# A change to a kernel

A Trainium2 kernel in raw Bass. Each change is traced through the code before it is run; then its result is given, and at the end why.

## The inputs

From the reference program:

~~~python
D_MODEL = 1024
BATCH = 1
SEQ = 1024
DEPTH = 1
A_HEADS = 4
A_QK_DIM = 64
A_WIDTH = A_HEADS * 2 * A_QK_DIM
Q_BLOCK = 128
N_BUCKETS = 32
MAX_DISTANCE = 128
B_HEADS = 4
B_HEAD_DIM = 64
B_WIDTH = B_HEADS * B_HEAD_DIM
B_DECAY_LORA = 64
B_AAA_LORA = 64
B_GATE_LORA = 128
B_LNX_EPS = 64e-5
C_GROUPS = 4
C_GROUP_DIM = 64
C_WIDTH = C_GROUPS * C_GROUP_DIM
CHUNK = 128
A_COLS = 3 * A_WIDTH
B_COLS = 3 * B_WIDTH + B_DECAY_LORA + B_AAA_LORA + B_GATE_LORA
C_COLS = 2 * C_WIDTH
IN_COLS = A_COLS + B_COLS + C_COLS
MIX_WIDTH = A_WIDTH + B_WIDTH + C_WIDTH
N_EXPERTS = 64
TOP_K = 8
N_GROUPS = 8
TOPK_GROUPS = 4
EXPERTS_PER_GROUP = N_EXPERTS // N_GROUPS
D_EXPERT = 256
D_SHARED = 256
ROUTED_SCALE = 2.5
EXPERT_BLOCK = 256
RMS_EPS = 1e-6
kernel_name = 'hybrid_diffattn_rwkv7_gmlp_moe_block'
~~~

The reference program's inputs, by name, type and shape:

~~~text
x: float32 [1, 1024, 1024]
c: float32 [1, 1024]
w_ada: float32 [1, 1024, 6144]
b_ada: float32 [1, 6144]
norm_pre_mix: float32 [1, 1024]
norm_post_mix: float32 [1, 1024]
norm_pre_ffn: float32 [1, 1024]
norm_post_ffn: float32 [1, 1024]
w_in: float32 [1, 1024, 3072]
w_out: float32 [1, 1024, 1024]
rel_bias_table: float32 [32, 4]
diff_lambda: float32 [1, 4, 64]
diff_subln: float32 [1, 128]
rwkv_mu: float32 [1, 1024]
rwkv_w0: float32 [1, 256]
rwkv_w2: float32 [1, 64, 256]
rwkv_a0: float32 [1, 256]
rwkv_a2: float32 [1, 64, 256]
rwkv_g2: float32 [1, 128, 256]
rwkv_k_k: float32 [1, 256]
rwkv_k_a: float32 [1, 256]
rwkv_r_k: float32 [1, 4, 64]
rwkv_lnx_g: float32 [1, 256]
rwkv_lnx_b: float32 [1, 256]
gmlp_ln_g: float32 [1, 256]
gmlp_ln_b: float32 [1, 256]
gmlp_w_s: float32 [1, 4, 128, 128]
gmlp_b_s: float32 [1, 4, 128]
router_w: float32 [1, 1024, 64]
router_bias: float32 [1, 64]
exp_w1: float32 [1, 64, 1024, 256]
exp_w3: float32 [1, 64, 1024, 256]
exp_w2: float32 [1, 64, 256, 1024]
shared_w1: float32 [1, 1024, 256]
shared_w3: float32 [1, 1024, 256]
shared_w2: float32 [1, 256, 1024]
~~~

## The kernel

This version passes the check below. Parts that the changes do not touch are left out, as marked.

~~~python
import concourse.bass as bass
from concourse import mybir
from contextlib import ExitStack
import math
import numpy as np
F32 = mybir.dt.float32
F32R = mybir.dt.float32r
ALU = mybir.AluOpType
ACT = mybir.ActivationFunctionType
AX = mybir.AxisListType
P = 128
D = 1024
S = 1024
NT = S // P
# ... lines 15 to 31 left out
class Steps:
    def __init__(self, eng, sem):
        self.eng, self.sem, self.n = eng, sem, 0
# ... lines 35 to 38 left out
    def restart(self):
        self.eng.sem_inc(self.sem, 1)
        self.eng.sem_clear(self.sem)
        self.n = 0
def project(nc, io, dr, keep):
# ... lines 44 to 50 left out
    with ExitStack() as ctx:
        sb = lambda n, s, dt=F32: ctx.enter_context(nc.sbuf_tensor(n, s, dt))
        spent = keep["spent"]
        def sem(n):
            spent.append(ctx.enter_context(nc.semaphore(n)))
            return spent[-1]
        hT = [sb(f"hT_{n}", [P, KC, S], F32R) for n in ("high", "low")]
        hT_at = (nc.sbuf_base + 31) // 32 * 32 - 2 * KC * S * 4
        w_at = hT_at + 2 * KC * S * 4
# ... lines 60 to 72 left out
        bank = [ctx.enter_context(nc.psum_tensor(f"pbank{n}", [P, BANK], F32)) for n in range(8)]
# ... lines 74 to 100 left out
        x_rstd, xn_ready, x_mm, hT_high, hT_low = sem("x_rstd"), [sem(f"xn_ready{b}") for b in range(2)], sem("x_mm"), sem("hT_high_done"), sem("hT_low_done")
# ... lines 102 to 114 left out
        block = ctx.enter_context(nc.Block())
        @block.sync
        def _(sp):
# ... lines 118 to 146 left out
            sp.wait_ge(x_mm, 2 * KC)
# ... lines 148 to 166 left out
            for h in range(AH):
                src = bass.AP(by_dist.tensor, h * P * 3 * P + P - 1, [[3 * P - 1, P], [1, 2 * P]])
# ... lines 169 to 175 left out
        def _(pool):
# ... lines 177 to 189 left out
            pool.wait_ge(x_mm, KC)
# ... lines 191 to 200 left out
        def _(act):
# ... lines 202 to 205 left out
            def split(g, i):
                act.wait_ge(w_in[g % 2][i], g // 2 * 16 + 16)
                act.copy(w_high[g % 2][:, pieces[i], :], w_raw[g % 2][:, pieces[i], :]).then_inc(high_done, 1)
# ... lines 209 to 215 left out
            for i in range(4):
                split(0, i)
# ... lines 218 to 223 left out
            for b in range(2):
                for k in range(KC):
                    if b == 0:
                        act.wait_ge(mod_ready, 1 + k // 4)
                    act.wait_ge(x_mm, b * KC + k + 1)
# ... lines 229 to 239 left out
            def evacuate(u):
# ... lines 241 to 245 left out
                if g == Z:
                    act.copy(z[:, n, :], src[:]).then_inc(proj_read, 1)
                elif g == V:
# ... lines 249 to 254 left out
                    act.copy(keep["v"][:, n, :], src[:]).then_inc(proj_read, 1)
                else:
# ... lines 257 to 263 left out
                    else:
                        act.copy(dst, src[:]).then_inc(proj_read, 1)
            for u in range(6 * UNITS):
                g, n = u // UNITS, u % UNITS
                if n % 2 == 1 and g < 5:
                    if g >= 1 and n == 1:
                        act.wait_ge(proj_mm, g * UNITS)
                    split(g + 1, n // 2)
# ... lines 272 to 282 left out
        def _(dve):
            step = Steps(dve, dve_step)
            tt, ts, stt = dve.tensor_tensor, dve.tensor_scalar, dve.scalar_tensor_tensor
# ... lines 286 to 294 left out
            step.then(ts(e_col[:], e_col[:], 1.0, None, ALU.add))
            step.then(dve.reciprocal(e_col[:], e_col[:]))
            step.then(tt(cond[:], c, e_col[:], ALU.mult))
            def ada_add(part, k, src):
                a = acc[part % 2][:]
                if k == 0:
                    q = ts(a, src, cond[:, 0:1], None, ALU.mult)
# ... lines 302 to 305 left out
            def ada_first_add(n, cs, k):
                a, src = acc[0][:, cs], ada_first[k][:, cs]
                dve.wait_ge(ada_in[n][k], 16)
                if k == 0:
                    q = ts(a, src, cond[:, 0:1], None, ALU.mult)
# ... lines 311 to 331 left out
            for b in range(2):
                for k in range(KC):
                    if b == 0 and k == KC - 1:
                        dve.wait_ge(x_rstd, 2)
                        for t in range(4, NT):
                            ts(x[t], x[t], xs[:, 2, t:t + 1], None, ALU.mult).then_inc(xn_ready[1], 1)
# ... lines 338 to 342 left out
                    else:
                        step.then(ts(zt[:], h_bank(b, k)[:], scale[:, k:k + 1], shift[:, k:k + 1], ALU.mult, ALU.add))
# ... lines 345 to 349 left out
            def gelu_arg(t):
                dve.wait_ge(proj_read, t + 1)
                step.then(tt(zt[:], z[:, t, :], z[:, t, :], ALU.mult))
                step.then(ts(zt[:], zt[:], GELU_3, GELU_1, ALU.mult, ALU.add))
                step.then(tt(zt[:], zt[:], z[:, t, :], ALU.mult))
                ts(zt[:], zt[:], -80.0, None, ALU.max).then_inc(arg_ready, 1)
            def gelu(t):
                v = z[:, t, CW:2 * CW]
                dve.wait_ge(e_ready, t + 1)
                step.then(ts(zt[:], zt[:], 1.0, None, ALU.add))
# ... lines 360 to 362 left out
                step.then(ts(st[:, 1:2], st[:, 0:1], -1.0 / CW, None, ALU.mult))
                ts(v, v, st[:, 1:2], None, ALU.add).then_inc(var_in, 1)
# ... lines 365 to 417 left out
            def bias_of(h):
                dve.wait_ge(bias_mm, h + 1)
                step.then(dve.tensor_copy(st[:, 0:1], ps_s[:, 0:1]))
                ts(bias_rows[:, h, :], ps_s[:, 0:3 * P], st[:, 0:1], None, ALU.subtract).then_inc(bias_rows_ready, 1)
# ... lines 422 to 434 left out
        def _(pe):
# ... lines 436 to 449 left out
            def transpose_x(b, k):
# ... lines 451 to 455 left out
                q.then_inc(x_mm, 1)
# ... lines 457 to 535 left out
def attend(nc, io, dr, keep):
    with ExitStack() as ctx:
        sb = lambda n, s: ctx.enter_context(nc.sbuf_tensor(n, s, F32))
        cleared, keep["spent"] = keep["spent"], []
        spent = keep["spent"]
        def sem(n):
            spent.append(ctx.enter_context(nc.semaphore(n)))
            return spent[-1]
# ... lines 544 to 546 left out
        p = [[sb(f"p{b}{m}", [P, (S, S // 2)[b]]) for m in range(2)] for b in range(2)]
        attn = [sb(f"attn{b}", [P, (S, S // 2)[b]]) for b in range(2)]
# ... lines 549 to 552 left out
        ps_long = ctx.enter_context(nc.psum_tensor("ps_long", [P, 2, S], F32))
        ps_short = ctx.enter_context(nc.psum_tensor("ps_short", [P, 2, S // 2], F32))
        ps_s = (ps_long, ps_short)
        ps_t, ps_o = (ctx.enter_context(nc.psum_tensor(n, [P, BANK], F32)) for n in ("ps_attnT", "ps_o"))
# ... lines 557 to 567 left out
        block = ctx.enter_context(nc.Block())
# ... lines 569 to 586 left out
        def _(act):
# ... lines 588 to 598 left out
            def copy_half(i, x):
# ... lines 600 to 603 left out
                act.copy(aT[i % 2][:, a:z, :], ps_t[:, 0:(z - a) * P].rearrange("p (a n) -> p a n", n=P)).then_inc(t_read, 1)
# ... lines 605 to 624 left out
        def _(dve):
            step = Steps(dve, dve_step)
            tt, ts, stt = dve.tensor_tensor, dve.tensor_scalar, dve.scalar_tensor_tensor
# ... lines 628 to 639 left out
            def lambdas():
# ... lines 641 to 645 left out
                step.then(ts(gain[:], gain[:], 1.0 - LAMBDA_INIT, None, ALU.mult))
                dve.wait_ge(lam_exp, 1)
                step.then(tt(lam[:, 0:1], lam[:, 3:4], lam[:, 2:3], ALU.subtract))
                step.then(ts(lam[:, 0:1], lam[:, 0:1], -LAMBDA_INIT, None, ALU.add))
# ... lines 650 to 712 left out
class Chunk:
    def __init__(self, sb, j):
# ... lines 715 to 725 left out
        self.ys, self.yq, self.yo = f("y", BW), f("y_sq", BW), f("y_out", BW)
# ... lines 727 to 737 left out
def rwkv(nc, io, dr, keep):
    HALF = math.exp(-0.5)
    with ExitStack() as ctx:
        sb = lambda n, s: ctx.enter_context(nc.sbuf_tensor(n, s, F32))
        cleared, keep["spent"] = keep["spent"], []
        spent = keep["spent"]
        def sem(n):
            spent.append(ctx.enter_context(nc.semaphore(n)))
            return spent[-1]
        bank = [ctx.enter_context(nc.psum_tensor(f"bank{n}", [P, BANK], F32)) for n in range(8)]
# ... lines 748 to 763 left out
        y_out = [sem(f"y_out{j}") for j in range(2)]
# ... lines 765 to 772 left out
        ta_mm, taT_ready, U_mm, U_ready, state_mm, state_ready, Y_mm, y_copy, y_var, y_rstd, y_ready = (sem(n) for n in (
            "ta_mm", "taT_ready", "U_mm", "U_ready", "state_mm", "state_ready", "Y_mm", "y_copy", "y_var", "y_rstd", "y_ready"))
# ... lines 775 to 791 left out
        at_mm = lambda c, k, e: (c * 7 + k) * 2 + e + 1
# ... lines 793 to 797 left out
        block = ctx.enter_context(nc.Block())
        @block.sync
        def _(sp):
            sp.wait_ge(keep["rwkv_in"], 16 * 14)
            sp.sem_inc(ready, 1)
            def store(c):
                sp.wait_ge(y_ready, c + 1)
                sp.dma_start(dr["ymix"][c * P:(c + 1) * P, AW:AW + BW], chunk[c % 2].yo[:]).then_inc(y_out[c % 2], 16)
# ... lines 806 to 808 left out
            for t in range(2):
                sp.wait_ge(y_out[t], 16)
# ... lines 811 to 814 left out
            for j in range(2):
                sp.wait_ge(y_out[j], 16 * NT // 2)
        @block.gpsimd
        def _(pool):
# ... lines 819 to 832 left out
            def bonus_value(c):
                w = chunk[c % 2]
                pool.wait_ge(bonus, c + 1)
                if c >= 2:
                    pool.wait_ge(y_ready, c - 1)
# ... lines 838 to 849 left out
        def _(act):
# ... lines 851 to 856 left out
            def copy_pow(c, k, e):
                dst = (pow2, pow4, pow8, None, pow2, pow4)[k]
                act.wait_ge(inv_mm, at_mm(c, k, e))
                if k in (2, 5):
                    q = act.copy(dst[:, e, 0], copies(e)[:, 0:2 * SUB].rearrange("p (h n) -> p h n", h=2))
                else:
                    q = act.copy(dst[:, e], copies(e)[:, 0:4 * SUB].rearrange("p (a h n) -> p a h n", a=2, h=2))
                if k == 4:
                    q = act.copy(rhs_half(chunk[c % 2], e), rhs_sums(e))
                q.then_inc(inv_copy, 1)
            def copy_taT(c):
                act.wait_ge(ta_mm, c + 1)
                act.copy(chunk[c % 2].taT[:], pair(bank[7][:, 2 * P:4 * P])).then_inc(taT_ready, 1)
# ... lines 870 to 882 left out
            def copy_ops(c):
                w = chunk[c % 2]
                act.wait_ge(ops_mm, c + 1)
                act.copy(arT_of[c % 3][:], bank[4][:].rearrange("p (a b n) -> p a b n", a=2, b=2))
                act.copy(w.bkT[:], bank[5][:].rearrange("p (a b n) -> p a b n", a=2, b=2)).then_inc(opsT_ready, 1)
            def copy_y(c):
                act.wait_ge(Y_mm, c + 1)
                if c >= 2:
                    act.wait_ge(y_ready, c - 1)
                act.copy(chunk[c % 2].ys[:], bank[7][:, 0:BW]).then_inc(y_copy, 1)
# ... lines 893 to 900 left out
            def new_state(c, u):
# ... lines 902 to 906 left out
                for e in range(2):
                    q = act.copy(new[half(e), :, e, :], Sx[(i + 1) % 2][half(e)])
# ... lines 909 to 914 left out
            def lr_sigmoid(c):
                act.wait_ge(lr_args, c + 1)
                act.copy(chunk[c % 2].lr[:, 0:64], mixed[c][:, 3 * BW + 64:3 * BW + 128])
                sigmoid(chunk[c % 2].lr[:, 64:256], lr_sig)
            def copy_lrT(c):
                act.wait_ge(lr_mm, c + 1)
                act.copy(chunk[c % 2].lrT[:], bank[6][:, 0:2 * P]).then_inc(lrT_ready, 1)
            def copy_gate(c):
                act.wait_ge(lora_mm, c + 1)
                if c >= 6:
                    act.wait_ge(y_ready, c - 5)
                act.copy(gate[c % 6][:], bank[7][:, 0:BW]).then_inc(g_ready, 1)
            def copy_X(c):
# ... lines 928 to 930 left out
                act.copy(chunk[c % 2].rhs[:, 1, :], bank[7][:, BW:2 * BW]).then_inc(X_ready, 1)
# ... lines 932 to 989 left out
        def _(dve):
            step = Steps(dve, dve_step)
            tt, ts, stt = dve.tensor_tensor, dve.tensor_scalar, dve.scalar_tensor_tensor
# ... lines 993 to 998 left out
            dve.sem_inc(state_ready, 1)
            dve.wait_ge(ready, 1)
            def add(c, k, e):
                w = chunk[c % 2]
                dst, src = (w.inv[:, heads(e), :], sums(e)) if k < 4 else (rhs_half(w, e), rhs_sums(e))
                dve.wait_ge(inv_mm, at_mm(c, k, e))
                tt(dst, dst, src, ALU.add).then_inc(inv_add, 1)
            def lr_arguments(c):
# ... lines 1007 to 1009 left out
                ts(w.lr[:, 64:128], p[:, 3 * BW:3 * BW + 64], 2.0, -80.0, ALU.mult, ALU.max)
                ts(w.lr[:, 128:256], p[:, 3 * BW + 128:], -80.0, None, ALU.max).then_inc(lr_args, 1)
# ... lines 1012 to 1015 left out
            def wa_argument(c):
# ... lines 1017 to 1019 left out
                ts(w.wa[:], w.wa[:], -80.0, None, ALU.max).then_inc(wa_ready, 1)
# ... lines 1021 to 1025 left out
            def kk_sum(c):
# ... lines 1027 to 1029 left out
                ts(s[:, 0, :], s[:, 0, :], 1e-24, None, ALU.max).then_inc(kk_ss, 1)
# ... lines 1031 to 1100 left out
            def y_final(c):
# ... lines 1102 to 1106 left out
                if c >= 2:
                    dve.wait_ge(y_out[c % 2], c // 2 * 16)
                tt(w.yo[:], w.ys[:], w.vb[:], ALU.add).then_inc(y_ready, 1)
# ... lines 1110 to 1366 left out
                    Y(c - 1)
                if here(c + 2):
                    transpose_lr(c + 2)
                if here(c + 1):
                    grams(c + 1)
                if here(c + 2):
                    lora(c + 2)
                if here(c):
                    inverse(c, 5, 1)
                    inverse(c, 6, 0)
                if here(c + 1):
                    A(c + 1)
                    X(c + 1)
                if here(c):
                    inverse(c, 6, 1)
E, F, TOP_K, NG, TOPK_GROUPS = 64, 256, 8, 8, 4
EG = E // NG
# ... lines 1384 to 1390 stand in the diff
W_OUT_AT, RWKV_AT, BIAS_AT = 191 * 1024, 171 * 1024, 202 * 1024
SLOTS_AT = 20640
XG_AT = [118944, 118944 + 4352, 165536, 165536 + 4352]
LISTS = S // P
DROP = -3.0e38
class RouteLane:
    def __init__(self, sb, bank, j):
        f = lambda n, *s: sb(f"{n}{j}", [P, *s])
        self.t0, self.t1, self.p0, self.p1 = bank[4 * j:4 * j + 4]
        self.ym, self.x, self.x2, self.h2, self.ysh = (f(n, D) for n in ("ymix_tile", "x_in", "x2_tile", "h2_tile", "y_shared"))
        self.yT = None if j == 0 else f("ymixT", KC, P)
        self.h2T = f("h2T", KC, P)
        self.sq = f("squares", D) if j == 0 else None
        self.h2T_high = None if j == 0 else sb("h2T_high1", [P, KC, P], F32R)
        self.st = f("norm_stats", 8)
        self.sc, self.bi, self.cand, self.left, self.sel, self.rw = (f(n, E) for n in (
            "scores", "biased", "candidates", "left", "selected", "route_w"))
# ... lines 1408 to 1410 left out
        self.dest = sb(f"list_dest{j}", [P, TOP_K], mybir.dt.int32)
        self.sg, self.acts, self.aT = f("sh_sig", F), f("sh_act", F), f("sh_actT", FC, P)
def norm_route_experts(nc, io, dr, keep, out):
    with ExitStack() as ctx:
        ends = {}
        def sb(n, s, dt=F32):
            made = ctx.enter_context(nc.sbuf_tensor(n, s, dt))
            ends[n] = nc.sbuf_base
            return made
        sem = lambda n: ctx.enter_context(nc.semaphore(n))
        cleared = keep["spent"]
        banks = ctx.enter_context(nc.psum_tensor("rbank", [P, 8, BANK], F32))
        bank = [banks[:, n, :] for n in range(8)]
        ident, upper, w_out, seen, tab, lists = (keep[n] for n in ("ident", "upper", "w_out", "seen", "tab", "list_ids"))
# ... lines 1425 to 1431 left out
        ones, strict, before = sb("ones", [P, P]), sb("strict", [P, P]), sb("group_before", [P, NG, NG])
# ... lines 1433 to 1447 left out
        thr, iota_b, slot_step, iota_c, empty = sb("thresholds", [E, 8]), sb("iota_b", [P, NB]), sb("slot_step", [E, P]), sb("iota_c", [P, 1]), sb("empty_row", [P, 1])
        cnt, more, nblk, end, ind, nbc = sb("counts", [E, 1]), sb("more", [E, 8]), sb("n_blocks", [E, 1]), sb("end", [E, 1]), sb("ended", [E, NB]), sb("nbc", [E, P])
        row_f, row, list_rows = sb("list_row_f", [P, 1]), sb("list_row", [P, 1], mybir.dt.int32), sb("list_rows", [P, P])
        ps_a, ps_b, ps_c = lane[0].t0, lane[0].t1, lane[1].t0
# ... lines 1452 to 1455 left out
        ym_in, acc_out, idx, idx_ready = keep["ym_in"], keep["acc_out"], keep["idx"], keep["idx_ready"]
        yT_high, yT_low, wo_high, wo_low, ws_high, ws_low, h2T_cast, h2T_low = (sem(n) for n in (
            "r_yT_high", "r_yT_low", "r_wo_high", "r_wo_low", "r_ws_high", "r_ws_low", "r_h2T_high", "r_h2T_low"))
        half_mm, yT_mm, proj_mm, up_mm, hT_mm, pos_mm, route_mm, aT_mm, down_mm = (sem(n) for n in (
# ... lines 1460 to 1464 left out
        sched_mm, sched_sums, sched_ends, row_ready, rows_in, rows_T, tab_done = (sem(n) for n in (
            "s_mm", "s_sums", "s_ends", "s_row_ready", "s_rows_in", "s_rows_T", "s_tab"))
        wt_done, first_in = sem("r_weights"), sem("s_first_in")
        first = sb("first_list", [P, 1])
        w13_in, xg_in = keep["w13_in"], keep["xg_in"]
        keep["x2_out"], keep["tab_done"], keep["rbank"] = x2_out, tab_done, banks
        stage = experts(nc, io, dr, keep, out, ctx)
# ... lines 1472 to 1478 left out
        PIECES = [(which, slice(half * KC // 2, (half + 1) * KC // 2)) for which in range(2) for half in range(2)]
        block = ctx.enter_context(nc.Block())
        @block.sync
        def _(sp):
# ... lines 1483 to 1500 left out
            sp.dma_start(dr["h2"][S:S + P, 0:D], lane[0].ysh[:]).then_inc(zero_out, 16)
            sp.dma_start(dr["h2"][S:S + P, D:], lane[0].ysh[:, 0:E]).then_inc(zero_out, 16)
            sp.dma_start(dr["acc"][S:S + P, :], lane[0].ysh[:]).then_inc(zero_out, 16)
            sp.dma_start(dr["lists"], io["c_lists"]).then_inc(lists_in, 16)
            for r in range(-1, NT + 2):
# ... lines 1506 to 1509 left out
                if r == NT:
                    for j in range(2):
                        sp.wait_ge(lists_out[j], nth(NT) * TOP_K)
                    sp.dma_start(first[:], dr["lists"][0:1, :].rearrange("r p -> p r")).then_inc(first_in, 16)
# ... lines 1514 to 1538 left out
        def _(pool):
# ... lines 1540 to 1544 left out
            for t in range(NT):
                w = lane[t % 2]
                pool.wait_ge(pos_done, t + 1)
                for n in range(TOP_K):
                    pool.indirect_dma_start(flat, bass.IndirectOffsetOnAxis(ap=w.dest[:, n:n + 1], axis=0), ids[:, t:t + 1], None).then_inc(lists_out[t % 2], 16)
# ... lines 1550 to 1554 left out
            pool.indirect_dma_start(list_rows[:], None, dr["lists"], bass.IndirectOffsetOnAxis(ap=row[:], axis=0)).then_inc(rows_in, 16)
# ... lines 1556 to 1561 left out
            for n in range(4):
                pool.wait_ge(idx_ready, n + 1)
                pool.indirect_dma_start(keep["xg"][n][:], None, dr["h2"], bass.IndirectOffsetOnAxis(ap=idx[n][:, 1:2], axis=0),
                                         bounds_check=S - 1, oob_is_err=False).then_inc(xg_in[n], 16)
            stage["gpsimd"](pool)
        @block.scalar
        def _(act):
# ... lines 1569 to 1571 left out
            def y_cast(t):
                w, high = lane[t % 2], y_parts(t)[0]
                act.wait_ge(yT_mm, t + 1)
                act.copy(high[:, 0:4, :], k4(w.t0[:]))
                act.copy(high[:, 4:8, :], k4(w.t1[:])).then_inc(yT_high, 1)
# ... lines 1577 to 1593 left out
            def h_copy(t):
                w = lane[t % 2]
                act.wait_ge(hT_mm, t + 1)
                if t >= 2:
                    act.wait_ge(up_mm, t - 1)
                act.copy(w.h2T[:, 0:4, :], k4(w.t0[:]))
                act.copy(w.h2T[:, 4:8, :], k4(w.t1[:])).then_inc(h2T_done, 1)
            def h_cast(t):
                act.wait_ge(h2T_done, t + 1)
                act.copy(h2T_s[t % 2][0][:], lane[t % 2].h2T[:]).then_inc(h2T_cast, 1)
# ... lines 1604 to 1613 left out
            def shared_out(t):
# ... lines 1615 to 1619 left out
                for n, src in enumerate((w.p0, w.p1)):
                    act.wait_ge(down_mm, 2 * t + n + 1)
                    act.copy(w.ysh[:, n * BANK:(n + 1) * BANK], src[:]).then_inc(ysh_done, 1)
            def split_first():
                act.wait_ge(w13_in[0], 64)
                for which, k in PIECES:
                    act.copy(stage["w13_s"][0][0][:, which, k], stage["w13"][:, 0, which, k]).then_inc(stage["w_high"], 1)
            y_cast(0)
            for k in range(KC):
                act.copy(w_out_s[0][:, k, :], w_out[:, k, :]).then_inc(wo_high, 1)
            y_cast(1)
            for r in range(-1, NT - 2):
# ... lines 1632 to 1645 left out
                if r == 0:
                    act.wait_ge(weights_in, 16 * 4)
                    for which, k in PIECES:
                        act.copy(ws13_s[0][:, which, k], ws13[:, which, k]).then_inc(ws_high, 1)
# ... lines 1650 to 1672 left out
        def _(dve):
            step = Steps(dve, dve_step)
            tt, ts, stt = dve.tensor_tensor, dve.tensor_scalar, dve.scalar_tensor_tensor
# ... lines 1676 to 1713 left out
            def shared_arg(t):
                w = lane[t % 2]
                dve.wait_ge(up_mm, t + 1)
                ts(w.sg[:], w.p1[:, 0:F], -80.0, None, ALU.max).then_inc(arg_done, 1)
# ... lines 1718 to 1730 left out
            def logits(t):
                w = lane[t % 2]
                dve.wait_ge(route_mm, t + 1)
                ts(w.sc[:], w.t1[:, 0:E], -80.0, None, ALU.max).then_inc(logit_done, 1)
            def score_groups(t):
                w = lane[t % 2]
                dve.wait_ge(exp_done, t + 1)
                step.then(ts(w.sc[:], w.sc[:], 1.0, None, ALU.add))
# ... lines 1739 to 1744 left out
            def choose(t):
# ... lines 1746 to 1752 left out
                step.then(ts(w.gr[:], w.gr[:], TOPK_GROUPS - 0.5, None, ALU.is_lt))
                step.then(ts(w.gs[:], w.gr[:], -NEG, NEG, ALU.mult, ALU.add))
# ... lines 1755 to 1760 left out
                ts(w.sel[:], w.left[:], DROP, None, ALU.is_equal).then_inc(sel_done, 1)
            def weigh(t):
# ... lines 1763 to 1766 left out
                step.then(ts(w.ws[:, 1:2], w.ws[:, 0:1], 1e-20, None, ALU.add))
# ... lines 1768 to 1770 left out
                ts(w.wt[:], w.rw[:], w.ws[:, 2:3], ROUTED_SCALE, ALU.mult, ALU.mult).then_inc(wt_done, 1)
            def places(t):
# ... lines 1773 to 1778 left out
                step.then(dve.max(w.top[:], w.left[:]))
                step.then(tt(seen[:], seen[:], w.sel[:], ALU.add))
                ts(w.dest[:], w.top[:], -1.0, None, ALU.add).then_inc(pos_done, 1)
            def block_counts():
                dve.wait_ge(sched_mm, 1)
                step.then(dve.tensor_copy(cnt[:], ps_a[0:E, 0:1]))
                step.then(ts(more[:], thr[:], cnt[:], None, ALU.is_lt))
                step.then(dve.tensor_reduce(nblk[:], more[:], AX.X, ALU.add))
                dve.tensor_copy(nbc[:], nblk[:].to_broadcast([E, P])).then_inc(sched_sums, 1)
            def block_ends():
                dve.wait_ge(sched_mm, 2)
                step.then(dve.tensor_copy(end[:], ps_b[0:E, 0:1]))
                ts(ind[:], iota_b[0:E, :], end[:], None, ALU.is_ge).then_inc(sched_ends, 1)
            def block_rows():
                dve.wait_ge(sched_mm, 3)
                step.then(stt(row_f[:], ps_b[:, 2 * E:2 * E + 1], float(LISTS), iota_c[:], ALU.mult, ALU.add))
                step.then(tt(row_f[:], row_f[:], ps_b[:, 2 * E + 1:2 * E + 2], ALU.subtract))
                ts(row[:], row_f[:], float(E * LISTS), None, ALU.min).then_inc(row_ready, 1)
# ... lines 1797 to 1804 stand in the diff
                step.then(dve.tensor_copy(lists[:, 0:P], ps_c[:, 0:P]))
                for j in range(1, 4):
                    dve.tensor_copy(idx[j][:, 1:2], lists[:, j:j + 1]).then_inc(idx_ready, 1)
            def first_row():
                dve.wait_ge(first_in, 16)
                dve.tensor_copy(idx[0][:, 1:2], first[:]).then_inc(idx_ready, 1)
            def split_first(pieces):
                for n in pieces:
                    which, k = PIECES[n]
                    dve.wait_ge(stage["w_high"], n + 1)
                    tt(stage["w13_s"][0][1][:, which, k], stage["w13"][:, 0, which, k], stage["w13_s"][0][0][:, which, k],
                       ALU.subtract).then_inc(stage["w_low"], 1)
            y_rest(0)
            for k in range(KC):
                dve.wait_ge(wo_high, k + 1)
                tt(w_out_s[1][:, k, :], w_out[:, k, :], w_out_s[0][:, k, :], ALU.subtract).then_inc(wo_low, 1)
            y_rest(1)
            for r in range(-1, NT - 2):
# ... lines 1823 to 1842 left out
                if r == 0:
                    for n, (which, k) in enumerate(PIECES):
                        dve.wait_ge(ws_high, n + 1)
                        tt(ws13_s[1][:, which, k], ws13[:, which, k], ws13_s[0][:, which, k], ALU.subtract).then_inc(ws_low, 1)
# ... lines 1847 to 1893 left out
        def _(pe):
# ... lines 1895 to 1938 left out
            def up(t, steps):
# ... lines 1940 to 1952 left out
                if steps[-1] == KC - 1:
                    q.then_inc(up_mm, 1)
# ... lines 1955 to 2028 left out
            mm(ps_b[0:E, 0:1], upper[0:E, 0:E], nblk[:], start=True, stop=True).then_inc(sched_mm, 1)
            up(NT - 1, range(4, KC))
            pe.wait_ge(sched_ends, 1)
            mm(ps_b[:, E:2 * E], nbc[:], upper[0:E, 0:E], start=True, stop=True)
            mm(ps_a[:, 0:NB], ones[0:E, :], ind[:], start=True, stop=True)
            mm(ps_b[:, 2 * E:2 * E + 1], ind[:, 0:P], ones[0:E, 0:1], start=True, stop=True)
            mm(ps_b[:, 2 * E + 1:2 * E + 2], ind[:, 0:P], nblk[:], start=True, stop=True)
            mm(ps_a[:, NB:2 * NB], slot_step[:], ind[:], start=True, stop=True).then_inc(sched_mm, 1)
# ... lines 2037 to 2043 left out
def experts(nc, io, dr, keep, out, ctx):
    DE = D + E
    sem = lambda n: ctx.enter_context(nc.semaphore(n))
    ident, tab, lists, tab_done, x2_out = keep["ident"], keep["tab"], keep["list_ids"], keep["tab_done"], keep["x2_out"]
# ... lines 2048 to 2052 left out
    idx, xg, acc_out = keep["idx"], keep["xg"], keep["acc_out"]
# ... lines 2054 to 2059 left out
    small = xg23 + 2 * row + 5 * D * 4
    w13_at = W_OUT_AT - P * 4
    xT = [at("xT_high", [P, KC, P], y1_at + D * 4, F32R), at("xT_low", [P, KC, P], small - D * 4, F32R)]
    w13_s = [[at(f"w13_{n}0", [P, 2, KC, F], w13_at + j * 4 * D * 4, F32R) for j, n in enumerate(("high", "low"))],
             [at("w13_high1", [P, 2, KC, F], half1, F32R), at("w13_low1", [P, 2, KC, F], xg23 + 2 * row, F32R)]]
    y = [at("y_rows0", [P, D], half1 + 4 * D * 4), at("y_rows1", [P, D], y1_at)]
    assert half1 + 5 * D * 4 <= xg23
    aT_s = [at("actT_high", [P, FC, P], w13_at + 8 * D * 4, F32R), keep["actT_low"]]
    wslot = [at(f"slot_w{j}", [P, 1], small + j * 32) for j in range(4)]
    assert small + 4 * 32 <= w13_at and w13_at + 8 * D * 4 + FC * P * 4 < 224 * 1024
    banks = keep["rbank"]
    k8 = lambda x: x.rearrange("p b (k n) -> p (b k) n", k=KC // 2)
    ps_x, ps_y, ps_h = banks[:, 0:2, :], banks[:, 2:4, :], banks[:, 4, :]
    ps_a = banks[:, 5, 0:FC * P].rearrange("p (k n) -> p k n", k=FC)
    list_turns = lists[:, 0:NB // 4 * 4].rearrange("p (n c) -> p c n", c=4)
    held = sem("held")
    w13_in, w2_in = keep["w13_in"], keep["w2_in"]
    w13_ready, w2_ready = sem("w13_ready"), sem("w2_ready")
# ... lines 2078 to 2086 stand in the diff
    acc_post = [nc.alloc_sbuf_tensor_at(f"acc_post{t}", [P, D], F32, offset=W_OUT_AT + t * D * 4) for t in range(NT)]
    squares = [nc.alloc_sbuf_tensor_at(f"acc_squares{n}", [P, D], F32, offset=half1 + n * D * 4) for n in range(2)]
# ... lines 2089 to 2095 stand in the diff
        return eng.value_load(tab[0:1, bass.ds(n, 1)], min_val=0, max_val=E - 1)
    def slot_of(eng, n):
        return eng.value_load(tab[0:1, bass.ds(n + NB, 1)], min_val=0, max_val=SLOTS - 1)
    def sync(sp):
        def load(e, s, turn, after):
            if after is not None:
                sp.wait_ge(w_low, sp.value_load(tab[0:1, bass.ds(after + ENDS4, 1)], min_val=4, max_val=4 * BLOCKS))
            if after is not None or s >= PREFETCHED:
                load_up(sp, io, keep, e, s)
            if after is not None or s:
                before = (s - 1) % SLOTS
                sp.wait_ge(w2_in[before], turn * 32 + (32 if s else 0))
                sp.sem_inc(w2_ready, 1)
            if after is not None:
                sp.wait_ge(d_low, sp.value_load(tab[0:1, bass.ds(after + ENDS, 1)], min_val=1, max_val=BLOCKS))
            if after is not None or s >= PREFETCHED:
                load_down(sp, io, keep, e, s)
            sp.wait_ge(w13_in[s], turn * 64 + 64)
            sp.sem_inc(w13_ready, 1)
        for s in range(SLOTS):
            load(s, s, 0, None)
        sp.wait_ge(tab_done, 1)
        with sp.Fori(1, E // SLOTS) as i:
            for s in range(SLOTS):
                load(i * SLOTS + s, s, i, i * SLOTS + s - SLOTS)
        sp.wait_ge(w2_in[SLOTS - 1], E // SLOTS * 32)
        sp.sem_inc(w2_ready, 1)
        for half in range(2):
            sp.wait_ge(w_low, sp.value_load(tab[0:1, ENDS4 + E - SLOTS + 1 + half:ENDS4 + E - SLOTS + 2 + half], min_val=4, max_val=4 * BLOCKS))
            for t in range(4 * half, 4 * half + 4):
# ... lines 2126 to 2132 stand in the diff
            sp.wait_ge(sums, t + 1)
            sp.dma_start(out[0][t * P:(t + 1) * P, :], x2[t]).then_inc(outs, 16)
        sp.wait_ge(outs, 16 * NT)
# ... lines 2136 to 2179 stand in the diff
        def silu(n):
            act.wait_ge(up_mm, n + 1)
            act.activation(sg[:], ps_h[:, 0:F], ACT.Silu).then_inc(silu_done, 1)
        def y_copy(n, j):
# ... lines 2184 to 2208 stand in the diff
        act.wait_ge(w_low, (nb + 3) // 4 * 16 + 8)
        for t in range(NT):
            act.wait_ge(acc_in[t], 16)
            f_after.then(act.activation(squares[t % 2][:], acc_tile[t][:], ACT.Square, accum_out=f_st[:, t, 0:1]))
            f_after.then(act.activation(f_st[:, t, 1:2], f_st[:, t, 0:1], ACT.Ln, scale=1.0 / D, bias=keep["eps"][:, 0:1]))
            act.activation(f_st[:, t, 2:3], f_st[:, t, 1:2], ACT.Exp, scale=-0.5).then_inc(f_rstd, 1)
    def vector(dve):
# ... lines 2216 to 2225 stand in the diff
                                  ALU.subtract).then_inc(w_low, 2)
# ... lines 2227 to 2234 stand in the diff
            dve.wait_ge(x_copied, n + 1)
            dve.tensor_tensor(xT[1][:], k8(ps_x), xT[0][:], ALU.subtract).then_inc(x_low, 1)
        def activate(n, j):
            dve.wait_ge(silu_done, n + 1)
# ... lines 2239 to 2256 stand in the diff
        dve.wait_ge(keep["post_in"], 16)
        def times_post(t):
            dve.wait_ge(acc_in[t], 16)
            dve.tensor_tensor(acc_post[t][:], acc_tile[t][:], post[:], ALU.mult).then_inc(posted, 1)
        times_post(0)
        for t in range(NT):
            if t + 1 < NT:
                times_post(t + 1)
            dve.wait_ge(keep["x2_in"][t // 4], 64)
            dve.wait_ge(posted, t + 1)
            dve.wait_ge(f_rstd, t + 1)
            dve.scalar_tensor_tensor(x2[t], acc_post[t][:], f_st[:, t, 2:3], x2[t], ALU.mult, ALU.add).then_inc(sums, 1)
    def tensor(pe):
        pe.wait_ge(tab_done, 1)
        nb = n_blocks(pe)
        pe.sem_inc(dn_mm, 1)
        def x_transpose(n, j, turn):
            pe.wait_ge(xg_in[j], turn * 16 + 16)
            for k in range(KC):
                q = pe.transpose(ps_x[:, k // 4, (k % 4) * P:(k % 4 + 1) * P], xg[j][:, 0:D].rearrange("p (c k) -> p k c", k=KC)[:, k, :], ident[:])
            q.then_inc(x_mm, 1)
        def up(n, par):
            pe.wait_ge(x_copied, n + 1)
            pe.wait_ge(w_high, n * 4 + 4)
            up_pass(n, par, 0, 0)
            pe.wait_ge(w_low, n * 4 + 4)
            up_pass(n, par, 0, 1)
            pe.wait_ge(x_low, n + 1)
            up_pass(n, par, 1, 0).then_inc(up_mm, 1)
        def up_pass(n, par, a, z):
            for k in range(KC):
                q = pe.matmul(ps_h.rearrange("p (a n) -> p a n", a=2), xT[a][:, k, :], w13_s[par][z][:, :, k, :],
                              start=(k + a + z == 0), stop=(k == KC - 1 and a == 1))
            return q
        def down(n):
            pe.wait_ge(y_ready, n + 1)
            pe.wait_ge(d_high, n + 1)
            down_pass(0, 0)
            pe.wait_ge(aT_ready, n + 1)
            down_pass(1, 0)
            pe.wait_ge(d_low, n + 1)
            down_pass(0, 1).then_inc(dn_mm, 1)
# ... lines 2299 to 2305 left out
        pe.wait_ge(idx_ready, 4)
        up(0, 0)
        x_transpose(1, 1, 0)
        with pe.Fori(0, TURNS) as i:
            with pe.If(nb > i * 4):
                for j in range(4):
                    b = i * 4 + j
                    pe.wait_ge(act_ready, b + 1)
                    for k in range(FC):
                        q = pe.transpose(ps_a[:, k, :], sg[:].rearrange("p (c k) -> p k c", k=FC)[:, k, :], ident[:])
                    q.then_inc(at_mm, 1)
# ... lines 2317 to 2321 left out
def load_up(eng, io, keep, e, s):
    w13 = keep["w_experts"][:, s, 0:2 * KC * F].rearrange("p (a k f) -> p a k f", a=2, k=KC)
    for which, name in enumerate(("exp_w1", "exp_w3")):
        view = io[name][0].rearrange("e (p k) f -> e p k f", p=P)[bass.ds(e, 1)].squeeze(0)
        for half in range(2):
            k = slice(half * KC // 2, (half + 1) * KC // 2)
            eng.dma_start(w13[:, which, k], view[:, k, :]).then_inc(keep["w13_in"][s], 16)
def load_down(eng, io, keep, e, s):
    w2 = keep["w_experts"][:, s, 2 * KC * F:].rearrange("p (k d) -> p k d", k=FC)
    view = io["exp_w2"][0].rearrange("e (p k) d -> e p k d", p=P)[bass.ds(e, 1)].squeeze(0)
    for half in range(FC):
        eng.dma_start(w2[:, half], view[:, half, :]).then_inc(keep["w2_in"][s], 16)
def t5_buckets(n):
    exact = N_BUCKETS // 2
    nf = np.maximum(n, 1).astype(np.float32)
    large = exact + (np.log(nf / exact) / math.log(MAX_DISTANCE / exact) * (N_BUCKETS - exact)).astype(np.int32)
    return np.where(n < exact, n, np.minimum(large, N_BUCKETS - 1))
def constants():
# ... lines 2340 to 2349 left out
    return {
# ... lines 2351 to 2359 left out
        "c_thresholds": f(np.broadcast_to([-1] + [P * n for n in range(1, S // P)], (E, 8))),
        "c_iota_b": f(np.arange(NB)[None, :]),
# ... lines 2362 to 2365 left out
        "c_empty": f(S + np.arange(P)[:, None]),
        "c_lists": f(np.broadcast_to(S + np.arange(P)[None, :], (E * LISTS + 1, P))),
        "c_list_at": f(np.arange(E)[None, :] * S + 1),
        "c_halves": f(-math.exp(-0.5) * np.concatenate([s < SUB, s >= SUB], 1)),
    }
def build(nc, io, out, dr):
    with ExitStack() as ctx:
        sb = lambda n, s: ctx.enter_context(nc.sbuf_tensor(n, s, F32))
        w2_high = ctx.enter_context(nc.sbuf_tensor("w2_high", [P, FC, D], F32R))
        keep = {"spent": [], "w2_high": w2_high, "ident": sb("ident", [P, P])}
        keep["upper_at"] = nc.sbuf_base
        keep["upper"] = sb("upper", [P, P])
        keep["eps"] = sb("eps", [P, 4])
        with ExitStack() as qkv:
            for n, s in (("qT", [P, AH, S]), ("kT", [P, AH, S]), ("v", [P, NT, AW])):
                keep[n] = qkv.enter_context(nc.sbuf_tensor(n, s, F32))
            keep["bias"] = nc.alloc_sbuf_tensor_at("bias", [P, AH, 2 * P], F32, offset=BIAS_AT)
            project(nc, io, dr, keep)
            keep["rwkv_in"] = ctx.enter_context(nc.semaphore("rwkv_in"))
            at, keep["rwkv"] = RWKV_AT, {}
            for n, s in (("wa0", [P, 2 * BW]), ("k_k", [P, BW]), ("k_a", [P, BW]), ("r_k", [P, BW]), ("lnx_g", [P, BW]),
                         ("lnx_b", [P, BW]), ("wa2", [P, 2 * BW]), ("g2", [P, BW]), ("mask4", [P, 4, SUB]), ("masks", [P, 4, SUB]), ("cum_m", [P, P]),
                         ("halves_m", [P, 2])):
                keep["rwkv"][n] = nc.alloc_sbuf_tensor_at(n, s, F32, offset=at)
                at += 4 * math.prod(s[1:])
            keep["mixed"] = [nc.alloc_sbuf_tensor_at(f"p_mixed{j}", [P, B_COLS], F32, offset=MIXED_AT + j * B_COLS * 4) for j in range(NT)]
            attend(nc, io, dr, keep)
        for n, s in (("seen", [P, E]), ("list_ids", [P, NB])):
            keep[n] = sb(n, s)
# ... lines 2395 to 2401 stand in the diff
        keep["idx"] = [ctx.enter_context(nc.sbuf_tensor(f"idx{j}", [P, 2], mybir.dt.int32)) for j in range(4)]
        keep["xg_in"], keep["acc_out"] = ([ctx.enter_context(nc.semaphore(f"{n}{j}")) for j in range(m)] for n, m in (("xg_in", 4), ("acc_out", 2)))
        keep["xg"] = [nc.alloc_sbuf_tensor_at(f"gathered{j}", [P, D + E], F32, offset=XG_AT[j]) for j in range(4)]
        for n in ("w13_in", "w2_in"):
            keep[n] = [ctx.enter_context(nc.semaphore(f"{n}{s}")) for s in range(SLOTS)]
        keep["w_out"] = nc.alloc_sbuf_tensor_at("w_out", [P, KC, D], F32, offset=W_OUT_AT)
        rwkv(nc, io, dr, keep)
        keep["post_in"], keep["x2_in"] = ctx.enter_context(nc.semaphore("post_in")), [ctx.enter_context(nc.semaphore(f"x2_kept_in{n}")) for n in range(2)]
        slots_at = (nc.sbuf_base + 31) // 32 * 32
        assert slots_at <= SLOTS_AT
        free_at, slots_at = slots_at, SLOTS_AT
        keep["w_experts"] = nc.alloc_sbuf_tensor_at("w_experts", [P, SLOTS, 3 * KC * F], F32, offset=slots_at)
        keep["parts_at"] = slots_at
        assert slots_at + SLOTS * 3 * KC * F * 4 <= XG_AT[0]
        keep["post2"] = nc.alloc_sbuf_tensor_at("post2", [P, D], F32, offset=slots_at + (3 * KC + 2 * KC) * F * 4)
        keep["x2"] = [nc.alloc_sbuf_tensor_at(f"x2_kept{half}", [P, 4, D], F32, offset=slots_at + (1 + half) * 3 * KC * F * 4) for half in range(2)]
        keep["acc_at"] = [slots_at + n * D * 4 for n in (0, 1, 2, 3, 4, 5, 11, 16, 17)]
        with nc.sbuf_tensor("w_prefetched", [P, (SLOTS_AT - free_at) // 4 + PREFETCHED * 3 * KC * F], F32):
# ... lines 2420 to 2425 left out
def kernel(**inputs):
# ... lines 2427 to 2433 left out
    out = nc.dram_tensor("out_x", (1, S, D), F32, kind="ExternalOutput").ap()
    dr = {
        "rows": nc.dram_tensor("rows", (1, 6 * D), F32).ap(),
        "mixed": nc.dram_tensor("mixed", (S, B_COLS), F32).ap(),
        "bias_by_dist": nc.dram_tensor("bias_by_dist", (AH, P, 3 * P), F32).ap(),
        "x2": nc.dram_tensor("x2", (S, D), F32).ap(),
        "h2": nc.dram_tensor("h2", (S + P, D + E), F32).ap(),
        "lists": nc.dram_tensor("lists", (E * LISTS + 1, P), F32).ap(),
        "acc": nc.dram_tensor("acc", (S + P, D), F32).ap(),
        "ymix": nc.dram_tensor("ymix", (S, D), F32).ap(),
# ... lines 2444 to 2447 left out
~~~

## The check

Each version is built for the chip and then run in the instruction-level simulator with its race detector on. The run must end, and the outputs must be finite and agree with the reference within bounds. A version can fail by a data race, a semaphore race, a deadlock, NaN or inf, wrong values, a read of memory that it has not written, or a refusal by the build. The simulator fills memory that was never written with NaN and refuses most reads of bytes that still belong to an earlier tile.

## Change 1, to the kernel above

~~~diff
--- before.py
+++ after.py
@@ -1384,7 +1384,7 @@
 FC = F // P
 ROUTED_SCALE = 2.5
 BLOCKS = E + (S * TOP_K - E) // P
-NB = BLOCKS + 6
+NB = BLOCKS + 9
 SLOTS, PREFETCHED = 4, 2
 MIXED_AT = 111 * 1024
 YMIX_AT = 165536
@@ -1797,8 +1797,9 @@
                 e_raw, slot = (ps_a[:, n * NB:(n + 1) * NB] for n in range(2))
                 ts(tab[0:1, 0:NB], e_raw[0:1, :], E - 1.0, None, ALU.min)
                 dve.tensor_copy(tab[0:1, NB:2 * NB], slot[0:1, :])
-                dve.tensor_copy(tab[0:1, 2 * NB:2 * NB + E], ps_b[0:1, E:2 * E])
-                ts(tab[0:1, 2 * NB + E:2 * NB + 2 * E], ps_b[0:1, E:2 * E], 4.0, None, ALU.mult).then_inc(tab_done, 1)
+                dve.memset(tab[0:1, 2 * NB:2 * NB + 1], 0)
+                dve.tensor_copy(tab[0:1, 2 * NB + 1:2 * NB + 1 + E], ps_b[0:1, E:2 * E])
+                ts(tab[0:1, 2 * NB + 1 + E:2 * NB + 1 + 2 * E], ps_b[0:1, E:2 * E], 4.0, None, ALU.mult).then_inc(tab_done, 1)
                 step.then(dve.tensor_copy(lists[:, P:NB], empty[:].to_broadcast([P, NB - P])))
             def first_rows():
                 dve.wait_ge(rows_T, 1)
@@ -2078,9 +2079,10 @@
     w_high, w_low, x_low = sem("w_high"), sem("w_low"), sem("x_low")
     aT_high, d_high, d_low = sem("aT_high"), sem("d_high"), sem("d_low")
     xg_in, idx_ready = keep["xg_in"], keep["idx_ready"]
-    x_mm, x_copied, xw_ready, up_mm, silu_done, act_ready, at_mm, aT_ready, dn_mm, y_ready, y_out, y_free = (
+    x_mm, x_copied, xw_ready, up_mm, silu_done, act_ready, at_mm, aT_ready, dn_mm, y_ready, y_free = (
         sem(n) for n in ("x_mm", "x_copied", "xw_ready", "up_mm", "silu_done", "act_ready",
-                         "at_mm", "aT_ready", "dn_mm", "y_ready", "e_y_out", "e_y_free"))
+                         "at_mm", "aT_ready", "dn_mm", "y_ready", "e_y_free"))
+    y_out = [sem(f"e_y_out{j}") for j in range(2)]
     TURNS = (BLOCKS + 3) // 4
     post, x2 = keep["post2"], [keep["x2"][t // 4][:, t % 4, :] for t in range(NT)]
     acc_tile = [nc.alloc_sbuf_tensor_at(f"acc_tile{t}", [P, D], F32, offset=keep["acc_at"][t]) for t in range(NT)]
@@ -2089,7 +2091,7 @@
     f_st = nc.alloc_sbuf_tensor_at("f_stats", [P, NT, 3], F32, offset=keep["acc_at"][NT])
     f_step, acc_in = sem("f_act_step"), [sem(f"acc_in{t}") for t in range(NT)]
     f_rstd, posted, sums, outs = sem("f_rstd"), sem("f_posted"), sem("f_sums"), sem("f_out")
-    ENDS, ENDS4 = 2 * NB, 2 * NB + E
+    STARTS, ENDS, ENDS4 = 2 * NB, 2 * NB + 1, 2 * NB + 1 + E
     def n_blocks(eng):
         return eng.value_load(tab[0:1, ENDS + E - 1:ENDS + E], min_val=E, max_val=BLOCKS)
     def expert_of(eng, n):
@@ -2126,7 +2128,10 @@
                 sp.dma_start(keep["x2"][half][:, t % 4, :], dr["x2"][t * P:(t + 1) * P, :]).then_inc(keep["x2_in"][half], 16)
         sp.wait_ge(d_low, sp.value_load(tab[0:1, ENDS + E - SLOTS + 1:ENDS + E - SLOTS + 2], min_val=1, max_val=BLOCKS))
         sp.dma_start(keep["post2"][:], dr["rows"][:, 5 * D:6 * D].partition_broadcast(P)).then_inc(keep["post_in"], 16)
-        sp.wait_ge(y_out, n_blocks(sp) * 16)
+        nb = n_blocks(sp)
+        sp.wait_ge(y_out[0], (nb + 1) // 2 * 16)
+        sp.sem_inc(held, 1)
+        sp.wait_ge(y_out[1], nb // 2 * 16)
         for t in range(NT):
             sp.dma_start(acc_tile[t][:], dr["acc"][t * P:(t + 1) * P, :]).then_inc(acc_in[t], 16)
         for t in range(NT):
@@ -2136,44 +2141,49 @@
     def gpsimd(pool):
         pool.wait_ge(tab_done, 1)
         nb = n_blocks(pool)
-        pool.sem_inc(y_free, 3)
+        pool.sem_inc(y_free, 2)
         def gather(n, j):
+            pool.wait_ge(x_mm, n - 3)
+            pool.wait_ge(xw_ready, n - 3)
             pool.wait_ge(idx_ready, n + 1)
             pool.sem_inc(held, 1)
             pool.indirect_dma_start(xg[j][:], None, dr["h2"], bass.IndirectOffsetOnAxis(ap=idx[j][:, 1:2], axis=0),
                                      bounds_check=S - 1, oob_is_err=False).then_inc(xg_in[j], 16)
         for j in range(2):
             pool.wait_ge(acc_out[j], 8 * NT)
+        gather(4, 0)
         with pool.Fori(0, TURNS) as i:
             with pool.If(nb > i * 4):
                 for j in range(4):
                     b = i * 4 + j
-                    pool.wait_ge(x_mm, b + 1)
-                    pool.wait_ge(xw_ready, b + 1)
-                    gather(b + 4, j)
+                    gather(b + 5, (j + 1) % 4)
+                    first_of = pool.value_load(tab[0:1, bass.ds(expert_of(pool, b) + STARTS, 1)], min_val=0, max_val=BLOCKS)
+                    pool.wait_ge(y_out[j % 2], (i * 2 + j // 2) * 16)
+                    pool.sem_inc(y_free, 1)
                     pool.wait_ge(y_ready, b + 2)
                     pool.sem_inc(held, 1)
-                    pool.wait_ge(y_out, b * 16)
-                    pool.sem_inc(y_free, 1)
+                    pool.wait_ge(y_out[(j + 1) % 2], (first_of + j % 2) // 2 * 16)
+                    pool.sem_inc(held, 1)
                     pool.indirect_dma_start(dr["acc"], bass.IndirectOffsetOnAxis(ap=idx[j][:, 0:1], axis=0), y[j % 2][:], None,
-                                            bounds_check=S - 1, oob_is_err=False, compute_op=ALU.add).then_inc(y_out, 16)
-        pool.wait_ge(y_out, (nb + 3) // 4 * 64)
+                                            bounds_check=S - 1, oob_is_err=False, compute_op=ALU.add).then_inc(y_out[j % 2], 16)
+        for j in range(2):
+            pool.wait_ge(y_out[j], (nb + 3) // 4 * 32)
+            pool.sem_inc(held, 1)
     def scalar(act):
         act.wait_ge(tab_done, 1)
         nb = n_blocks(act)
-        def x_copy(n, j):
+        def x_copy(n, j, e):
             act.wait_ge(x_mm, n + 1)
             act.copy(xT[0][:], k8(ps_x)).then_inc(x_copied, 1)
-            act.copy(wslot[j][:], xg[j][:, bass.ds(expert_of(act, n) + D, 1)]).then_inc(xw_ready, 1)
-        def split(n, par, which):
-            e, w = expert_of(act, n), slot_of(act, n)
+            act.copy(wslot[j][:], xg[j][:, bass.ds(e + D, 1)]).then_inc(xw_ready, 1)
+        def split(par, which, e, w):
             act.wait_ge(w13_ready, e + 1)
             for a in which:
                 act.copy(w13_s[par][0][:, a], w13[:, bass.ds(w, 1), a].squeeze(1)).then_inc(w_high, 2)
-        def down_operands(n):
+        def act_high(n):
             act.wait_ge(at_mm, n + 1)
             act.copy(aT_s[0][:], ps_a).then_inc(aT_high, 1)
-            e, w = expert_of(act, n), slot_of(act, n)
+        def down_high(n, e, w):
             act.wait_ge(w2_ready, e + 1)
             act.wait_ge(dn_mm, n + 1)
             act.copy(w2_s[0][:], w2[:, bass.ds(w, 1)].squeeze(1)).then_inc(d_high, 1)
@@ -2184,25 +2194,32 @@
             act.wait_ge(y_free, n + 3)
             act.wait_ge(dn_mm, n + 2)
             act.copy(y[j % 2][:].rearrange("p (b n) -> p b n", b=2), ps_y).then_inc(y_ready, 1)
-        x_copy(0, 0)
+        first = [(expert_of(act, n), slot_of(act, n)) for n in range(3)]
+        x_copy(0, 0, first[0][0])
         act.wait_ge(x2_out[1], 8 * NT)
-        split(1, 1, range(2))
+        split(1, range(2), *first[1])
         act.wait_ge(acc_out[0], 8 * NT)
         silu(0)
-        x_copy(1, 1)
-        split(2, 0, range(1))
+        x_copy(1, 1, first[1][0])
+        split(0, range(1), *first[2])
         act.wait_ge(acc_out[1], 8 * NT)
         with act.Fori(0, TURNS) as i:
             with act.If(nb > i * 4):
+                block_of = {n: (expert_of(act, i * 4 + n), slot_of(act, i * 4 + n)) for n in (0, 2, 3)}
                 for j in range(4):
                     b = i * 4 + j
-                    down_operands(b)
+                    act_high(b)
+                    down_high(b, *block_of[j])
                     y_copy(b - 1, (j + 3) % 4)
-                    split(b + 2, j % 2, range(1, 2))
+                    split(j % 2, range(1, 2), *block_of[j + 2])
+                    if j == 0:
+                        block_of[1] = expert_of(act, i * 4 + 1), slot_of(act, i * 4 + 1)
+                    else:
+                        block_of[j + 3] = expert_of(act, b + 3), slot_of(act, b + 3)
                     act.wait_ge(act_ready, b + 1)
                     silu(b + 1)
-                    x_copy(b + 2, (j + 2) % 4)
-                    split(b + 3, (j + 1) % 2, range(1))
+                    x_copy(b + 2, (j + 2) % 4, block_of[j + 2][0])
+                    split((j + 1) % 2, range(1), *block_of[j + 3])
         y_copy((nb + 3) // 4 * 4 - 1, 3)
         load_exp_and_ln(nc, act)
         f_after = Steps(act, f_step)
@@ -2216,10 +2233,9 @@
         dve.wait_ge(tab_done, 1)
         nb = n_blocks(dve)
         def indices(i, j):
-            dve.wait_ge(y_free, i * 4 + j + 1)
-            dve.tensor_copy(idx[j][:], list_turns[:, j, bass.ds(i, 2)]).then_inc(idx_ready, 1)
-        def split_rest(n, par, which):
-            w = slot_of(dve, n)
+            dve.wait_ge(y_free, i * 4 + j + 2)
+            dve.tensor_copy(idx[(j + 1) % 4][:], list_turns[:, (j + 1) % 4, bass.ds(i + (j + 1) // 4, 2)]).then_inc(idx_ready, 1)
+        def split_rest(n, par, which, w):
             for a in which:
                 dve.wait_ge(w_high, n * 4 + 2 * a + 2)
                 dve.tensor_tensor(w13_s[par][1][:, a], w13[:, bass.ds(w, 1), a].squeeze(1), w13_s[par][0][:, a],
@@ -2227,8 +2243,7 @@
         def act_rest(n):
             dve.wait_ge(aT_high, n + 1)
             dve.tensor_tensor(aT_s[1][:], ps_a, aT_s[0][:], ALU.subtract).then_inc(aT_ready, 1)
-        def down_rest(n):
-            w = slot_of(dve, n)
+        def down_rest(n, w):
             dve.wait_ge(d_high, n + 1)
             dve.tensor_tensor(w2_s[1][:], w2[:, bass.ds(w, 1)].squeeze(1), w2_s[0][:], ALU.subtract).then_inc(d_low, 1)
         def x_rest(n):
@@ -2239,18 +2254,22 @@
             dve.wait_ge(xw_ready, n + 1)
             dve.scalar_tensor_tensor(sg[:], sg[:], wslot[j][:], ps_h[:, F:2 * F], ALU.mult, ALU.mult).then_inc(act_ready, 1)
         x_rest(0)
-        split_rest(1, 1, range(2))
+        dve.tensor_copy(idx[0][:], list_turns[:, 0, 0:2]).then_inc(idx_ready, 1)
+        split_rest(1, 1, range(2), slot_of(dve, 1))
         activate(0, 0)
         x_rest(1)
         with dve.Fori(0, TURNS) as i:
             with dve.If(nb > i * 4):
+                slots = {n: slot_of(dve, i * 4 + n) for n in (2, 0)}
                 for j in range(4):
                     b = i * 4 + j
-                    split_rest(b + 2, j % 2, range(1))
+                    split_rest(b + 2, j % 2, range(1), slots[j + 2])
                     act_rest(b)
                     indices(i, j)
-                    down_rest(b)
-                    split_rest(b + 2, j % 2, range(1, 2))
+                    down_rest(b, slots[j])
+                    for n in (1, 3) if j == 0 else (j + 3,) if j < 3 else ():
+                        slots[n] = slot_of(dve, i * 4 + n)
+                    split_rest(b + 2, j % 2, range(1, 2), slots[j + 2])
                     activate(b + 1, (j + 1) % 4)
                     x_rest(b + 2)
         dve.wait_ge(y_ready, (nb + 3) // 4 * 4 + 1)
@@ -2395,7 +2414,7 @@
         second_half = (nc.sbuf_base - keep["upper_at"]) // 4
         sb("actT_low_end", [P, P])
         keep["actT_low"] = nc.alloc_sbuf_tensor_at("actT_low", [P, FC, second_half], F32R, offset=keep["upper_at"])[:, :, 0:P]
-        keep["tab"] = ctx.enter_context(nc.sbuf_tensor("tab", [1, 2 * NB + 2 * E], mybir.dt.int32))
+        keep["tab"] = ctx.enter_context(nc.sbuf_tensor("tab", [1, 2 * NB + 1 + 2 * E], mybir.dt.int32))
         keep["ym_in"] = [ctx.enter_context(nc.semaphore(f"ymix_in{j}")) for j in range(2)]
         keep["ymix_first"] = [nc.alloc_sbuf_tensor_at(f"ymix_first{j}", [P, D], F32, offset=YMIX_AT + j * D * 4) for j in range(2)]
         keep["idx_ready"] = ctx.enter_context(nc.semaphore("idx_ready"))
~~~

### Trace

1. Hunks in order.
- `NB` goes from BLOCKS+6 to BLOCKS+9.
- `tab` gains a zero word at 2*NB, and the ends move up by one.
- `y_out` becomes two semaphores by block parity, and STARTS/ENDS/ENDS4 follow.
- sp's final waits are split, with a `held` increment between them.
- `gather` takes over the `x_mm`/`xw_ready` waits and runs one block earlier; `y_free` starts at 2; the scatter waits on `first_of`.
- act loads expert and slot registers ahead.
- dve writes `idx` one block ahead and loads slots ahead.
- The `tab` allocation grows by 7 words.

2. Sizes. BLOCKS = 64 + 8128//128 = 127, so NB goes 133→136 and TURNS = 32. `ps_a` holds 2*136 = 272 fp32 words, under the 512 of a bank. `lists[:, P:NB]` is 8 columns, all filled from `empty`. `list_turns` is 136/4 = 34 turns. The largest read is at i=31, j=3: `bass.ds(32, 2)`, turns 32 and 33, in bounds. With 133 there were 33 turns and it would not fit, which explains the +9.

3. Space. `list_ids` goes 532→544 bytes, both 544 after 32-byte rounding; `iota_b` and `ended` behave alike. `tab` goes 1576→1604, rounded 1600→1632. The visible lasting tensors are 8192 (w2_high) + 512 + 512 + 32 + 256 + 544 + 512 + 1632 + 4*32 = 12320, against `SLOTS_AT` 20640. The initial base and the operands of lines 2054 to 2059 are left out, so the room between is not fully visible. `w_prefetched` absorbs the shift of `free_at`, so later tensors keep their place. Growth is 32 bytes.

4. Who writes the new `tab` word? `dve.memset(tab[0:1, 2 * NB:2 * NB + 1], 0)` writes word 272. Ends go to 273..336 and four times the ends to 337..400; the allocation is 401. `tab_done` rides on the last of these dve instructions, and the Trainium skill (PSUM page) calls the VectorE queue strict FIFO; this sequence has no mutual reads. STARTS+e reads word 272+e: zero for e=0, otherwise ends[e-1]. For e=63 this is word 335, ends[62]. All printed users take STARTS, ENDS or ENDS4 by name.

5. `idx` contents. Column 0 is the scatter list and column 1 the list four blocks later. The copy before the loop gives idx[0] blocks 0 and 4. `indices(0,0)` gives idx[1] blocks 1 and 5; at i=0, j=3, idx[0] gets turn 1, blocks 4 and 8. `idx_ready` is 4 from the first stage, 5 after the early copy, and b+6 after `indices` of b. `gather(4,0)` waits for 5; `gather(b + 5, (j + 1) % 4)` waits for b+6. The counts agree.

6. Is `idx` overwritten while a DMA still reads it? At block b dve writes idx[(b+1)%4], read by scatter b-3 and gather b+1. It waits `y_free` b+2 = 2 + b increments, so pool's increment of b-1 has passed, after y_out[(b-1)%2] reached floor((b-1)/2)*16, covering scatter b-3. Gather b+1 is covered by `x_rest(b + 1)` in the previous dve block, behind x_copied, x_mm and xg_in. For b=0, `x_rest(1)` precedes. For the early copy, `x_rest(0)` precedes and no scatter exists. Both readers are ordered.

7. Does scatter b see its list? idx[b%4] was written by `indices` of b-1, and pool's gather of b+4 waited for that count earlier. For b=0, gather(4) waited for 5. Settled by those waits.

8. Is `xg` free when gathered? gather(n) waits x_mm and xw_ready at n-3, i.e. transpose and weight copy of block n-4. With n=4 that is 1 and 1. For n=132 (b=127) it needs 129: x_copy(b+2) at b=126 supplies x_copied 129 and xw_ready 129. The last gather uses list 132, an empty one, dropped by `bounds_check=S - 1`.

9. Reuse of `y`. `y_copy(n)` waits `y_free` n+3, which is pool's increment for block n itself, after y_out[n%2] ≥ floor(n/2)*16. For n=5: i=1, j=1, (2+0)*16 = 32, blocks 1 and 3 complete, so y[1] is free. For n=-1 the initial 2 suffices. The initial value dropping from 3 to 2 matches the earlier position of the increment.

10. Two scatters can now be in flight. Can they add to the same row? The DMA page of the Trainium skill warns that accumulates on the same bytes lose additions. Same parity is ordered through b-2. Other parity: for even b the odd blocks below first_of number first_of//2; for odd b the even ones number (first_of+1)//2. With first_of=5, b=6: wait 2*16 on y_out[1], blocks 1 and 3. Block 5 may be in flight, but it belongs to the same expert, and a token selects an expert once, so rows are distinct. With first_of=6, b=6: 3*16, block 5 included. Padding rows are S or more and dropped. Padded blocks use expert 63 and only empty lists.

11. Would the detector object to unordered indirect writes with distinct targets? The `lists_out` scatters issue eight to one DRAM tensor with no waits between them, with distinct dynamic targets. That code passes, which supports judgement by real addresses; the added compute_op leaves a small residue.

12. Can a y_out wait be met by mixed increments? The skill's DMA page says two DMAs sharing one semaphore can fill a count early. Scatter b issues only after y_out[b%2] holds all previous ones, so one is in flight per semaphore. sp waits ceil(nb/2)*16 and floor(nb/2)*16; for nb=127, 64 and 63. The final pool waits are 32 per turn each, two scatters per parity. `held` is incremented by sp as well, but no printed line waits on it.

13. Is there a cycle? Pool b needs idx_ready b+6, hence dve at b with y_free b+2 from pool b-1, x_mm b+2 from PE, and xw_ready b+2 from act block b-1. Pool then raises y_free to b+3 before it waits y_ready b+2, supplied by y_copy(b) in act block b+1, or after the loop for the last. `indices` of b+1 also needs only b+3. Gathers run further ahead than before. No cycle forms; PE lines 2317 to 2321 are left out.

14. Register lookups. act uses block_of 0,2,3, then loads 1 at j=0, 4, 5, 6 at j=1, 2, 3. down_high takes [j], split [j+2], x_copy [j+2], the next split [j+3], each present. At i=31 the largest index is 130, slot word 266, below 272. dve loads 2,0, then 1 and 3, then 4, then 5; split_rest takes j+2 ≤ 5. Prologue arguments match blocks 0, 1, 2. About a dozen values are live on act; the Trainium skill does not give a register limit.

15. Weighing. Every count and index closes. The riskiest new access is the accumulating scatter beside its neighbour, closed by `pool.wait_ge(y_out[(j + 1) % 2], (first_of + j % 2) // 2 * 16)` with the same-parity wait. Small residues are unseen space and registers. The forecast is a clean run.

Verdict before the run: it passes the check (chance of passing: 85 in 100).

### Result

The version passed the check. It also gave the right result on a Trainium2 chip.

## Why change 1 passed

A near version failed with a data race:

~~~text
RaceCondition: Single-core race (core 0)
WRITE(idx0) without proper synchronization with prior op READ(idx0) that updates xg_in0 to 16, but this WRITE only waited on xg_in0 >= 0.
Prior Instruction I-8765 :  PL DMACopy out=[dt.float32@gathered0_4436_set:[[1088, 128], [1, 1088]]] in=[dt.float32@h2_set:[[1088, 1152], [1, 1088]], dt.int32@idx0_set+1:[[2, 128], [1, 1]], R[Pool_val_1023_8763]] queue=qPoolDynamic mode=Copy oob_is_err=False cce_op=AluOpType.bypass single_packet=False ant_dge_precooked=False  update:S[xg_in0]+=16
Current Instruction I-10766 : DVE TensorCopy out=[dt.int32@idx0_set:[[2, 128], [1, 2]]] in=[dt.float32@list_ids_set:[[136, 128], [4, 2]]]  update:S[idx_ready]++1
~~~

From that version to this one:

~~~diff
--- before.py
+++ after.py
@@ -2254,6 +2254,6 @@
             dve.wait_ge(xw_ready, n + 1)
             dve.scalar_tensor_tensor(sg[:], sg[:], wslot[j][:], ps_h[:, F:2 * F], ALU.mult, ALU.mult).then_inc(act_ready, 1)
+        x_rest(0)
         dve.tensor_copy(idx[0][:], list_turns[:, 0, 0:2]).then_inc(idx_ready, 1)
-        x_rest(0)
         split_rest(1, 1, range(2), slot_of(dve, 1))
         activate(0, 0)
~~~

The easiest place to break is the new early write of `idx[0]`. The first-stage gather reads `idx[n][:, 1:2]` to fill `xg[0]`, and the new `dve.tensor_copy(idx[0][:], list_turns[:, 0, 0:2])` rewrites both columns. The copy itself waits on nothing. It is safe because `x_rest(0)` stands before it on the Vector queue: that waits `x_copied` 1, which act raises after `x_mm` 1, which PE raises after `pe.wait_ge(xg_in[j], turn * 16 + 16)`. Gather 0 has therefore completed.

The near version differs only in having `x_rest(0)` after the copy. Its message names exactly this pair: the Pool DMACopy I-8765 reads `idx0` and raises `xg_in0` to 16, and the DVE TensorCopy I-10766 writes `idx0` having waited only for `xg_in0 >= 0`. The deciding rule, from the message and the code, is that a compute engine's overwrite of an index buffer must follow the completion of the DMA that reads the old indices, directly or through a chain. The `idx_ready` increment that gather 0 waits for says that the indices were written, not that gather 0 has read them.

Inside the loop, `indices` writes `idx[(j + 1) % 4]`. There `x_rest(b + 1)` of the previous block covers gather b+1, and `dve.wait_ge(y_free, i * 4 + j + 2)` covers scatter b-3.

The trace in hindsight. The forecast was right. Step 6 decided it: it named `x_rest(0)` as the cover for the early copy and followed the chain through `x_copied`, `x_mm` and `xg_in`. The values 127, 136, 34 turns, words 272, 335 and 401, 12320 bytes, `idx_ready` b+6 and final waits 64 and 63 all hold. Step 15 ranked the accumulating scatter above the `idx[0]` copy, though the near version shows that the copy hangs on one line's place. Steps 3, 13 and 14 left room, PE lines and the register limit open, and step 11 guessed at how the detector judges indirect writes. The pass settles space and registers for this version, and deadlock and the detector for the paths that the run executed; the correct chip run settles only that run's result.

To carry over. When an index buffer's refill moves ahead of a loop, check that the writing engine has already waited, directly or through a chain, for the completion of the DMA that reads the old indices. A semaphore that only says the indices were written does not cover this.
